# A change to a kernel

A Trainium2 kernel in raw Bass. Each change is traced through the code before it is run; then its result is given, and at the end why.

## The inputs

From the reference program:

~~~python
D_MODEL = 1024
BATCH = 1
SEQ = 512
DEPTH = 1
DEC_BATCH = 8
DEC_SEQ = 4
PAST_LEN = 4096
PAGE_SIZE = 128
RWKV_HEADS = 8
RWKV_HEAD_DIM = 64
RWKV_WIDTH = RWKV_HEADS * RWKV_HEAD_DIM
LORA_W = 64
LORA_A = 64
LORA_V = 32
LORA_G = 128
RWKV_SPLITS = (RWKV_WIDTH, 2 * RWKV_WIDTH, 3 * RWKV_WIDTH, 3 * RWKV_WIDTH + LORA_W, 3 * RWKV_WIDTH + LORA_W + LORA_A)
RWKV_COLS = 3 * RWKV_WIDTH + LORA_W + LORA_A + LORA_G
GN_EPS = RWKV_HEAD_DIM * 1e-5
CONV_WIDTH = 31
CONV_CH = 512
CONV_BUF = CONV_WIDTH - 1
N_MEM = 256
MEM_HEADS = 4
MEM_HEAD_DIM = 128
MEM_WIDTH = MEM_HEADS * MEM_HEAD_DIM
N_BRANCH = 3
OFF_GLU = RWKV_COLS
OFF_Q = OFF_GLU + 2 * CONV_CH
OFF_GATE = OFF_Q + MEM_WIDTH
IN_COLS = OFF_GATE + N_BRANCH * D_MODEL
N_EXPERTS = 128
TOP_K = 8
D_EXPERT = 256
D_SHARED = 256
ROUTED_SCALE = 2.5
MOE_BLOCK = 64
LN_EPS = 1e-5
ALPHA = (2 * DEPTH) ** 0.25
BETA = (8 * DEPTH) ** -0.25
kernel_name = 'rwkv7_conformer_memattn_moe_deepnorm_step'
~~~

The reference program's inputs, by name, type and shape:

~~~text
x_prompt: float32 [1, 512, 1024]
x_sample: float32 [8, 4, 1024]
state_wkv: float32 [1, 8, 8, 64, 64]
state_shift: float32 [1, 8, 1024]
state_conv: float32 [1, 8, 30, 512]
cache_mem_k: float32 [1, 8, 256, 4, 128]
cache_mem_v: float32 [1, 8, 256, 4, 128]
mem_prompt: float32 [1, 256, 1024]
w_in: float32 [1, 1024, 6400]
w_in_vmix: float32 [0, 1024, 32]
mu_shift: float32 [1, 1792]
mu_vmix: float32 [0, 32]
w0: float32 [1, 512]
w_up: float32 [1, 64, 512]
a0: float32 [1, 512]
a_up: float32 [1, 64, 512]
v0: float32 [0, 512]
v_up: float32 [0, 32, 512]
g_up: float32 [1, 128, 512]
k_k: float32 [1, 512]
k_a: float32 [1, 512]
r_k: float32 [1, 8, 64]
lnx_g: float32 [1, 512]
lnx_b: float32 [1, 512]
w_o_a: float32 [1, 512, 1024]
conv_w: float32 [1, 31, 512]
conv_b: float32 [1, 512]
cn_g: float32 [1, 512]
cn_b: float32 [1, 512]
w_o_b: float32 [1, 512, 1024]
w_mem_kv: float32 [1, 1024, 1024]
w_o_c: float32 [1, 512, 1024]
w_out: float32 [1, 1024, 1024]
ln1_g: float32 [1, 1024]
ln1_b: float32 [1, 1024]
ln2_g: float32 [1, 1024]
ln2_b: float32 [1, 1024]
w_router: float32 [1, 1024, 128]
b_router: float32 [1, 128]
w_e1: float32 [1, 128, 1024, 256]
w_e3: float32 [1, 128, 1024, 256]
w_e2: float32 [1, 128, 256, 1024]
w_s1: float32 [1, 1024, 256]
w_s3: float32 [1, 1024, 256]
w_s2: float32 [1, 256, 1024]
~~~

## The kernel

This version passes the check below. Parts that the changes do not touch are left out, as marked.

~~~python
from contextlib import ExitStack
import concourse.bass as bass
from concourse import mybir
F32 = mybir.dt.float32
U32 = mybir.dt.uint32
I32 = mybir.dt.int32
ALU = mybir.AluOpType
ACT = mybir.ActivationFunctionType
AX = mybir.AxisListType
ds = bass.ds
P = 128
D = 1024
KD = D // P
SEQ, BS, TS = 512, 8, 4
SB = TS + 1
NS = BS * SB
NT = SEQ + NS
HALF = NT // 2
W = 512
KW = W // P
HD = 64
CH = 64
# ... lines 23 to 32 left out
NE, TOPK, DE = 128, 8, 256
ALPHA = 2.0 ** 0.25
# ... lines 35 to 37 left out
ROUTED = 2.5
SLOTS = 64
FAR = 8192.0
TILES = [(i * P, P) for i in range(SEQ // P)] + [(SEQ, NS)]
NTT = len(TILES)
# ... lines 43 to 53 left out
O_RATE = O_PROJ + N_PROJ * PW
O_AGATE = O_RATE + KW * NT
O_OUTG = O_AGATE + KW * NT
O_KKEY = O_OUTG + KW * NT
# ... lines 58 to 63 left out
O_TOP = 38400
# ... lines 65 to 70 left out
        self.arena = self.sb("arena", [P, ARENA])
        self.ident = self.sb("ident", [P, P])
        self.fold = self.sb("fold", [P, HD])
        self.upper = self.sb("upper", [P, 2, P])
        self.lower = self.sb("lower", [P, P])
        self.ones = self.sb("ones", [P, P])
# ... lines 77 to 81 left out
        self.row = self.sb("row", [P, NTT])
        self.valid = self.sb("valid", [P, 1])
# ... lines 84 to 86 left out
        self.ps = [ctx.enter_context(nc.psum_tensor(f"bank{i}", [P, 512], F32)) for i in range(8)]
    def sb(self, name, shape, dt=F32):
        return self.ctx.enter_context(self.nc.sbuf_tensor(name, shape, dt))
    def sem(self, name):
        if name not in self.sems:
            self.sems[name] = self.nc.alloc_semaphore(name=name)
        return self.sems[name]
# ... lines 94 to 101 left out
    def at(self, offset, *shape):
        n = 1
        for s in shape:
            n *= s
        assert offset + n <= ARENA
        v = self.arena[:, offset:offset + n]
        if len(shape) == 2:
            return v.rearrange("p (a b) -> p a b", a=shape[0])
        if len(shape) == 3:
            return v.rearrange("p (a b c) -> p a b c", a=shape[0], b=shape[1])
        if len(shape) == 4:
            return v.rearrange("p (a b c d) -> p a b c d", a=shape[0], b=shape[1], c=shape[2])
        return v
def sample_cols(ap):
    return ap.rearrange("p (b s) -> p b s", s=SB)[:, :, 1:SB]
# ... lines 117 to 130 left out
    for i, (c0, n) in enumerate(TILES):
# ... lines 132 to 251 left out
O_SY = O_SV[1] - TS * HD // 2
O_SSTATE = O_WBUF + 1024
O_STMP = O_TOP + 2 * WEXP
# ... lines 255 to 276 left out
O_SQUARES = O_OUTG
O_LORA = O_BKEY
O_RESTART = O_LORA + 2 * W
O_NORM = O_RESTART + SEQ
assert O_NORM + NT <= O_EXT
O_SMALL = O_TMP + PW
# ... lines 283 to 296 left out
O_STATS = O_TMP1 + PW
# ... lines 298 to 303 left out
    i, rest = divmod(q - first, every)
    return i if rest == 0 and 0 <= i < count else None
def stage_front(nc, m, io):
# ... lines 307 to 321 left out
    small = m.at(O_SMALL, 32)
    one_mu, one_ka = small[:, 0:N_RWT], small[:, N_RWT:N_RWT + KW]
    stats, sstat = m.at(O_STATS, 16), m.at(O_STATS + 16, 4, BS)
# ... lines 325 to 327 left out
    up, down, before = m.at(O_UP, KW, SEQ), m.at(O_DOWN, KW, SEQ), cum
    squares, norm, restart = m.at(O_SQUARES, KW, NT), m.at(O_NORM, NT), m.at(O_RESTART, SEQ)
# ... lines 330 to 336 left out
    SCALE = float(P) ** -0.5
    sem = m.sem
# ... lines 339 to 347 left out
    with nc.Block() as block:
# ... lines 349 to 528 left out
            def scores(h):
                pe.wait_ge(sem("kT_ready"), 2)
                if h >= 1:
                    pe.wait_ge(sem("probsT_ready"), 2 * h)
                    if h == 2:
                        pe.wait_ge(s_gcop, 1)
                    else:
                        pe.wait_ge(s_lc, {1: 3, 3: 8}[h])
                for i in range(4):
                    mm = pe.matmul(m.ps[4 + i // 2][:, (i % 2) * NM:(i % 2 + 1) * NM], q_in[:, h, i * P:(i + 1) * P],
                                   kT[:, h, :], start=True, stop=True)
                mm.then_inc(sem("scores_done"), 1)
# ... lines 541 to 664 left out
        def _(act):
# ... lines 666 to 699 left out
            def attend(q):
# ... lines 701 to 726 left out
                if h is not None:
                    act.wait_ge(sem("maxima"), h + 1)
                    for i in range(4):
                        last = act.activation(probs[:, i, :], m.ps[4 + i // 2][:, (i % 2) * NM:(i % 2 + 1) * NM], ACT.Exp,
                                              bias=stats[:, i:i + 1], scale=SCALE, accum_out=stats[:, 8 + i:9 + i])
# ... lines 732 to 743 left out
            def prepare(q):
# ... lines 745 to 749 left out
                for g, (at, bank) in enumerate(LORA_AT):
                    if at == q:
                        j, out, vec = g // 2, (rate, agate)[g % 2], (V_W0, V_A0)[g % 2]
                        act.wait_ge(s_lora, g + 1)
                        for h, (a, b) in enumerate(halves):
                            last = act.activation(out[:, j, a:b], m.ps[bank + h][:, 0:HALF], ACT.Sigmoid,
                                                  bias=m.vec[:, vec + j:vec + j + 1])
# ... lines 757 to 799 left out
        def _(dve):
# ... lines 801 to 822 left out
            for j in range(KW):
                cols = sample_cols(conv[:, j, SEQ:NT])
# ... lines 825 to 960 left out
def wkv_programs(m, io):
# ... lines 962 to 965 left out
    up, down, before = m.at(O_UP, KW, SEQ), m.at(O_DOWN, KW, SEQ), m.at(O_BEFORE, KW, NT)
# ... lines 967 to 981 left out
    LEVELS = 6
    heads = [slice(h * HD, (h + 1) * HD) for h in range(2)]
    sem = m.sem
    s_bd, s_v = sem("chunk_vectors"), sem("chunk_values")
    s_gram, s_ma, s_mb = sem("gram"), sem("gram_masked"), sem("key_gram_masked")
    s_sq, s_na, s_r = sem("squared"), sem("squared_copied"), sem("inverse_grown")
    s_u, s_un, s_sa, s_sac = sem("rhs_done"), sem("rhs_copied"), sem("sa_done"), sem("sa_copied")
# ... lines 989 to 1004 left out
    sy, st, stmp = m.at(O_SY, TS, R32), m.at(O_SSTATE, R32, HD), m.at(O_STMP, 8, HD)
# ... lines 1006 to 1074 left out
    def tensor(pe):
        def product(out, w, x, **flags):
            for r in heads:
                mm = pe.matmul(out[r], w[r], x[r], **flags)
            return mm
        def chunk(n, u):
# ... lines 1081 to 1090 left out
            for lv in range(LEVELS):
                for p in range(KW):
# ... lines 1093 to 1103 left out
                    cols = 128 if lv < LEVELS - 2 else 64
# ... lines 1105 to 1130 left out
    def scalar(act):
        def values(n, u):
            act.activation(vvec[u], val[:, :, ds(n * CH, CH)], ACT.Copy).then_inc(s_v, 1)
        def chunk(n, u, more):
            if more:
                values(n + 1, 1 - u)
            for lv in range(LEVELS - 1):
                for p in range(KW):
                    act.wait_ge(s_sq, 24 * n + KW * lv + p + 1)
                    first = 1 if lv < LEVELS - 2 else 2
# ... lines 1141 to 1148 left out
            for p in range(KW):
                act.wait_ge(s_y, 4 * n + p + 1)
                act.activation(yout[:, p, ds(n * CH, CH)], b(p)[:, 0:64], ACT.Copy).then_inc(s_yc, 1)
# ... lines 1152 to 1155 left out
        act.activation(sout[0:HD].rearrange("p a b -> p (a b)"), m.ps[KW][0:HD, :], ACT.Copy).then_inc(sem("state_rows"), 1)
# ... lines 1157 to 1159 left out
    def vector(dve):
        def vectors(n, u):
            cols = ds(n * CH, CH)
# ... lines 1163 to 1165 left out
            dve.tensor_tensor(kvec[u], key[:, :, cols], up[:, :, cols], ALU.mult).then_inc(s_bd, 1)
        def chunk(n, u, more):
# ... lines 1168 to 1177 left out
            for lv in range(1, LEVELS):
                for p in range(KW):
                    if lv < LEVELS - 1:
                        dve.wait_ge(s_na, 20 * n + KW * lv + p + 1)
                    else:
                        dve.wait_ge(s_sq, 24 * n + KW * lv + p + 1)
# ... lines 1184 to 1188 left out
            for p in range(KW):
                dve.wait_ge(s_st, 4 * n + p + 1)
                dve.wait_ge(s_sa, 4 * n + p + 1)
# ... lines 1192 to 1205 left out
O_MERGED = O_KKEY
# ... lines 1207 to 1219 left out
def merge_programs(m, io):
# ... lines 1221 to 1227 left out
    merged = m.at(O_MERGED, KD, NT)
# ... lines 1229 to 1232 left out
    wout, ws = m.at(O_WOUT, KD, D), [m.at(o, KD, DE) for o in O_WS]
    w_in = io["w_in"][0].rearrange("(k p) n -> p k n", p=P)
    sem = m.sem
# ... lines 1236 to 1238 left out
    I = KD // 2
    halves = [slice(h * HALF, (h + 1) * HALF) for h in range(2)]
    prompt = [slice(h * SEQ // 2, (h + 1) * SEQ // 2) for h in range(2)]
    def sample_bank():
        return m.ps[0][:, 0:KW * NS].rearrange("p (j n) -> p j n", j=KW)
    def sync(sp):
# ... lines 1245 to 1251 left out
        for x in range(3):
# ... lines 1253 to 1255 left out
            if x == 1:
                w = io["w_out"][0].rearrange("(k p) n -> p k n", p=P)
                for k in range(0, KD, 4):
                    sp.dma_start(wout[:, k:k + 4, :], w[:, k:k + 4, :]).then_inc(sem("w_out_loaded"), 16)
            if x == 2:
                for y, name in enumerate(("w_s1", "w_s3")):
                    sp.dma_start(ws[y], io[name][0].rearrange("(k p) n -> p k n", p=P)).then_inc(sem("shared_loaded"), 16)
            with sp.Fori(1 if x == 0 else 0, I) as i:
# ... lines 1264 to 1269 stand in the diff
            pe.wait_ge(s_free, 8 * x + 2 * i + u + 1)
            for k in range(KD):
                for h in range(2):
                    mm = pe.matmul(m.ps[4 * u + h][:, 0:HALF], gw[u][:, k, :], xT[:, k, halves[h]],
                                   start=(k == 0), stop=(k == KD - 1))
            mm.then_inc(s_g, 1)
        def branch_product(x, i, u):
            for k in range(KW):
                for h in range(2):
                    mm = pe.matmul(m.ps[4 * u + 2 + h][:, 0:HALF], ow[u][:, k, :], order[x][2][:, k, halves[h]],
# ... lines 1280 to 1289 left out
        def channel_sums(src):
            for h in range(2):
                for j in range(KW):
                    mm = pe.matmul(m.ps[h][:, 0:HALF], m.ones[:, :], src[:, j, halves[h]], start=(j == 0), stop=(j == KW - 1))
# ... lines 1294 to 1336 left out
        pe.wait_ge(sem("rwkv_ready"), 1)
# ... lines 1338 to 1342 left out
    def scalar(act):
# ... lines 1344 to 1350 left out
        for i in range(I):
# ... lines 1352 to 1356 left out
            for h in range(2):
# ... lines 1358 to 1364 left out
                else:
                    for j in range(KW):
                        last = act.activation(ysq[:, j, prompt[h]], m.ps[2 * j + h][:, 0:SEQ // 2], ACT.Sqrt, scale=1.0 / HD,
                                              bias=m.eps[:, 0:1])
# ... lines 1369 to 1372 left out
        for j in range(KW):
            last = act.activation(conv[:, j, :], conv[:, j, :], ACT.Silu, scale=m.vec[:, V_CG + j:V_CG + j + 1],
                                  bias=m.vec[:, V_CBB + j:V_CBB + j + 1])
# ... lines 1376 to 1389 left out
    def vector(dve):
# ... lines 1391 to 1435 left out
        for i in range(I):
            for u in range(2):
# ... lines 1438 to 1456 left out
                if (i, u) == (3, 0):
# ... lines 1458 to 1462 left out
                    for j in range(KW):
                        finish(j, slice(SEQ, NT))
        dve.sem_inc(sem("rwkv_ready"), 1)
# ... lines 1466 to 1493 left out
O_WOUT = O_TOP
O_XROWS = O_PROJ + 8 * D
O_LNZ = O_XROWS + 2 * D
O_WS = (O_LNZ + 2 * D, O_RATE)
assert O_GTMP + NT <= O_WS[0] and O_WS[0] + KD * DE <= O_RATE
O_JUNK = O_RATE + KD * DE
O_WR = O_JUNK + D
O_BR = O_WR + D
O_MSTAT = O_BR + NE
O_SCORE = O_MSTAT + 64
O_WEXP = (O_TOP, O_TOP + WEXP, 0, WEXP)
AHEAD = 2
NEP = NE + 2 * AHEAD
O_PLACE = O_SCORE + NTT * NE
O_HT = O_MERGED + KD * NT
O_INFO = O_HT + KD * NT
O_LN = O_INFO + NTT * NEP * 3
# ... lines 1511 to 1543 stand in the diff
    sel, rest, picked = (m.at(O_ROUTE + x * NTT * NE, NTT, NE) for x in range(3))
    top8, small = m.at(O_ROUTE + 3 * NTT * NE, NTT, 8), m.at(O_ROUTE + 3 * NTT * NE + 8 * NTT, 32)
    rank, gated = m.at(O_JUNK, NTT, NE), m.at(O_WR, NTT, NE)
    xg, yg = m.at(O_XG, 2, D), m.at(O_YG, 2, D)
    xt, onehot = m.at(O_XTE, 2, KD, P), m.at(O_OH, 2, NTT, 2, SLOTS)
    hid, sil, hidT, gates = m.at(O_HE, DE), m.at(O_SE, DE), m.at(O_HTE, 2, P), m.at(O_GATES, 4)
    weights = [m.at(o, 3, 2 * D) for o in O_WEXP]
    w13 = [w[:, 0:2, :].rearrange("p x (c n) -> p x c n", c=KD) for w in weights]
    w2 = [w[:, 2, :].rearrange("p (c n) -> p c n", c=2) for w in weights]
    sem = m.sem
    s_pick, s_pos = sem("experts_picked"), sem("queue_places")
    s_z, s_mean, s_sq = sem("z_product"), sem("z_mean"), sem("z_squares")
    s_var, s_dev, s_h = sem("z_variance"), sem("z_deviation"), sem("h_rows_ready")
    s_ht0, s_hc0, s_rt, s_rc = sem("h_turned"), sem("h_turned_copied"), sem("router_done"), sem("router_copied")
    s_sh, s_ss, s_sa = sem("shared_hidden"), sem("shared_silu"), sem("shared_act")
    s_oh, s_slot, s_idx = sem("one_hot_ready"), sem("slots_found"), sem("slot_indices_ready")
    s_in = [sem(f"rows_gathered_{v}") for v in range(2)]
    s_out = [sem(f"rows_scattered_{v}") for v in range(2)]
# ... lines 1562 to 1564 left out
    s_yv, s_ya = sem("output_scaled_vector"), sem("output_scaled_scalar")
    s_w13 = [sem(f"expert_w13_{v}") for v in range(2)]
    s_w2 = [sem(f"expert_w2_{v}") for v in range(2)]
# ... lines 1568 to 1581 stand in the diff
            for i, (c0, n) in enumerate(TILES):
                if i == NTT - 1:
                    sp.wait_ge(s_z, NTT)
                    for e in (0, 1):
                        prefetch_expert(sp, m, io, e)
                sp.wait_ge(s_h, i + 1)
                sp.dma_start(io["h_rows"][c0:c0 + n, :], z[0:n, i % 2, :]).then_inc(sem(f"h_rows_out_{i % 2}"), 16)
            for x, name in enumerate(("ln2_g", "ln2_b")):
                sp.dma_start(lnp[:, x, :], io[name][0:1, :].to_broadcast([P, D])).then_inc(sem("ln2_loaded"), 16)
            count = rounds(sp)
            def load(r, done, v, e):
                sp.wait_ge(s_gu, NP * r + done + 1)
                for t in range(2):
                    load_w13(sp, m, io, e + t, 2 * v + t, s_w13[v])
                sp.wait_ge(s_y, NP * r + done + 1)
# ... lines 1597 to 1606 left out
            for i, (c0, n) in enumerate(TILES[:-1]):
                sp.dma_start(res[:, i, :], io["h_rows"][c0:c0 + n, :]).then_inc(sem("h_rows_back"), 16)
            for t in range(TS):
                sp.dma_start(res[t:BS * TS:TS, NTT - 1, :], io["h_rows"][SEQ + 1 + t:NT:SB, :]).then_inc(sem("h_rows_back"), 16)
            sp.dma_start(w2s, io["w_s2"][0].rearrange("(k p) n -> p k n", p=P)).then_inc(sem("shared_down_loaded"), 16)
        @block.gpsimd
        def _(pool):
            pool.memset(score[:, NTT - 1, :], 1.0).then_inc(sem("score_zeroed"), 1)
            for x, name in enumerate(("ln1_g", "ln1_b")):
                pool.dma_start(lnp[:, x, :], io[name][0:1, :].to_broadcast([P, D]))\
                    .then_inc(sem("ln1_loaded"), 16)
            for i, (c0, n) in enumerate(TILES):
                if i >= 2:
                    pool.wait_ge(s_mean, i - 1)
                if i < NTT - 1:
                    pool.dma_start(xr[:, i % 2, :], io["x_prompt"][0, c0:c0 + n, :]).then_inc(sem(f"x_again_{i}"), 16)
                else:
                    pool.dma_start(xr[0:NS:SB, i % 2, :], io["state_shift"][0]).then_inc(sem(f"x_again_{i}"), 16)
# ... lines 1625 to 1636 stand in the diff
                pool.sem_inc(sem("gathers_begun"), 1)
                pool.indirect_dma_start(xg[:, v, :], None, io["h_rows"][:, :],
                                        bass.IndirectOffsetOnAxis(ap=m.index[:, w, 0:1], axis=0),
                                        bounds_check=NT - 1, oob_is_err=False).then_inc(s_in[v], 16)
            pool.sem_inc(s_t, 2)
            for n in range(AHEAD):
                gather(n, n, n)
            count = rounds(pool)
            with pool.Fori(0, count) as r:
                with pool.Fori(0, NP // 4) as i:
                    for u in range(4):
                        n = 4 * i + u
                        gather(NP * r + n + AHEAD, u % 2, (u + AHEAD) % 4)
# ... lines 1650 to 1652 left out
                        pool.indirect_dma_start(io["routed_rows"][:, :],
                                                bass.IndirectOffsetOnAxis(ap=m.index[:, u, 1:2], axis=0),
                                                yg[:, u % 2, :], None,
# ... lines 1656 to 1670 stand in the diff
                if i >= 1:
                    pe.wait_ge(s_hc0, i)
                for k in range(KD):
                    mm = pe.transpose(m.ps[4 + k // 4][:, (k % 4) * n:(k % 4 + 1) * n], z[0:n, i % 2, k * P:(k + 1) * P],
                                      m.ident[0:n, 0:n])
                mm.then_inc(s_ht0, 1)
# ... lines 1677 to 1696 stand in the diff
                for i in range(NTT):
                    mm = pe.matmul(p_slot[:, 0:6], onehot[:, v, i].rearrange("p e s -> p (e s)"),
                                   info[:, i, ds(2 * n, 2), :].rearrange("p e x -> p (e x)"), start=(i == 0), stop=(i == NTT - 1))
                mm.then_inc(s_slot, 1)
            def turn(v):
# ... lines 1702 to 1737 stand in the diff
                with pe.Fori(0, NP // 2) as i:
                    for v in range(2):
                        n = 2 * i + v
# ... lines 1741 to 1753 left out
                        find_slots(NP * r + n + AHEAD, n + AHEAD, v)
# ... lines 1755 to 1761 left out
                                    mm = pe.matmul(p_y[h][t * S:(t + 1) * S, :], hidT[:, j, t * S:(t + 1) * S],
                                                   w2[2 * v + t][:, j, h * 512:(h + 1) * 512], start=(j == 0), stop=(j == 1))
# ... lines 1764 to 1769 stand in the diff
                for g in range(2):
# ... lines 1771 to 1798 stand in the diff
            with act.Fori(0, count) as r:
                with act.Fori(0, NP // 4) as i:
                    for u in range(4):
                        n = 4 * i + u
                        act.wait_ge(s_gu, NP * r + n + 1)
                        act.activation(sil, p_gu[:, 0:DE], ACT.Silu).then_inc(s_sil, 1)
                        copy_turned(NP * r + n + 1, 1 - u % 2)
                        act.wait_ge(s_y, NP * r + n + 1)
                        act.wait_ge(s_out[u % 2], (16 * NP // 2) * r + 32 * i + 16 * (u // 2) + 16)
                        act.activation(yg[:, u % 2, 512:D], p_y[1][:, :], ACT.Copy, scale=gates[:, u:u + 1]).then_inc(s_ya, 1)
        @block.vector
        def _(dve):
            slot5 = m.slot[:, 0:S].rearrange("p (a e s) -> p a e s", a=1, e=1).to_broadcast([P, NTT, 2, S])
            def one_hot(n, v):
                at = place[:, :, ds(2 * n, 2)].rearrange("p a (e o) -> p a e o", o=1).to_broadcast([P, NTT, 2, S])
                dve.tensor_tensor(onehot[:, v], slot5, at, ALU.is_equal).then_inc(s_oh, 1)
            def slots_out(g, w):
                dve.wait_ge(s_slot, g + 1)
                for t in range(2):
                    rows = slice(t * S, (t + 1) * S)
# ... lines 1819 to 1832 stand in the diff
                if i >= 2:
                    dve.wait_ge(sem(f"h_rows_out_{i % 2}"), 16 * (i // 2))
# ... lines 1835 to 1841 stand in the diff
                dve.drain()
# ... lines 1843 to 1918 stand in the diff
                    for u in range(4):
                        n = 4 * i + u
                        one_hot(n + AHEAD, u % 2)
                        dve.wait_ge(s_sil, NP * r + n + 1)
                        dve.tensor_tensor(hid, p_gu[:, DE:2 * DE], sil, ALU.mult).then_inc(s_hid, 1)
                        dve.wait_ge(s_ht, NP * r + n + 1)
                        dve.tensor_copy(hidT.rearrange("p j s -> p (j s)"), p_ht[:, 0:2 * P]).then_inc(s_hc, 1)
                        dve.wait_ge(s_out[u % 2], (16 * NP // 2) * r + 32 * i + 16 * (u // 2) + 16)
                        slots_out(NP * r + n + AHEAD, (u + AHEAD) % 4)
# ... lines 1928 to 1930 left out
                for v in range(2):
                    dve.wait_ge(s_out[v], (16 * NP // 2) * r + 16 * NP // 2 + 16)
                    dve.wait_ge(s_in[v], (16 * NP // 2) * r + 16 * NP // 2 + 16)
                dve.tensor_scalar(place, place, -float(S), None, ALU.add)
                dve.drain()
O_PART = (0, TOPK * D, O_TOP, O_SSAM + 2 * BS * TS, 0)
O_CSTAT = O_PLACE
assert 2 * TOPK * D <= O_RES and O_PART[3] + TOPK * D <= O_LN and O_CSTAT + 8 * NTT <= O_SACT and O_TOP + TOPK * D + D <= ARENA
RES_ROWS = [P] * (NTT - 1) + [BS * TS]
def stage_combine(nc, m, io):
    part, z = [m.at(o, TOPK, D) for o in O_PART], m.at(O_RES, NTT, D)
    lnp, stats = m.at(O_LN, 2, D), m.at(O_CSTAT, NTT, 8)
    ssam = m.at(O_SSAM, 2, BS * TS)
    sact, w2s, junk = m.at(O_SACT, 2, NT), m.at(O_W2S, 2, D), m.at(O_TOP + TOPK * D, D)
    sem = m.sem
    s_low, s_high, s_sum, s_sq, s_var, s_dev, s_y = (
        sem(f"final_{x}") for x in ("low_ranks", "high_ranks", "sum", "squares", "variance", "deviation", "rows"))
    def bank(i, h):
        return m.ps[2 * (i % 4) + h]
    with nc.Block() as block:
        @block.sync
        def _(sp):
            routed = io["routed_rows"].rearrange("(t k) d -> t k d", k=TOPK)
            for i, (c0, n) in enumerate(TILES[:-1]):
                for x in range(2):
                    sp.dma_start(part[i][:, 4 * x:4 * x + 4, :], routed[c0:c0 + n, 4 * x:4 * x + 4, :])\
# ... lines 1957 to 1963 left out
            for i, (c0, n) in enumerate(TILES):
                sp.wait_ge(s_y, i + 1)
                if i < NTT - 1:
                    sp.dma_start(io["out_y_p"][0, c0:c0 + n, :], z[:, i, :]).then_inc(sem("outputs_written"), 16)
# ... lines 1968 to 1971 left out
        def _(pe):
            pe.wait_ge(sem("shared_down_loaded"), 16)
            for i, n in enumerate(RES_ROWS):
                if i >= 4:
                    pe.wait_ge(s_sum, i - 3)
                for h in range(2):
                    cols = slice(h * 512, (h + 1) * 512)
# ... lines 1979 to 1982 left out
                for k in range(4):
                    for h in range(2):
                        cols = slice(h * 512, (h + 1) * 512)
# ... lines 1986 to 1988 left out
        def _(act):
            for i, n in enumerate(RES_ROWS):
                zi, st = z[0:n, i, :], stats[0:n, i, :]
                act.wait_ge(s_sum, i + 1)
                act.activation(junk[0:n, :], zi, ACT.Square, bias=st[:, 1:2], accum_out=st[:, 2:3]).then_inc(s_sq, 1)
                act.wait_ge(s_sq, i + 1)
                act.activation(st[:, 4:5], st[:, 2:3], ACT.Sqrt, scale=1.0 / D, bias=m.eps[0:n, 1:2]).then_inc(s_dev, 1)
                act.wait_ge(s_var, i + 1)
                act.activation(zi, zi, ACT.Identity, scale=st[:, 5:6], bias=st[:, 6:7]).then_inc(sem("final_normed"), 1)
        @block.vector
        def _(dve):
            def high(i, n):
                zi, rows = z[0:n, i, :], part[i][0:n, 4:8, :].rearrange("p k d -> p (k d)")
# ... lines 2002 to 2007 left out
            def total(i, n):
                zi, st = z[0:n, i, :], stats[0:n, i, :]
                dve.wait_ge(s_low, i + 1)
                dve.wait_ge(s_high, i + 1)
                for h in range(2):
                    cols = slice(h * 512, (h + 1) * 512)
# ... lines 2014 to 2018 left out
                dve.tensor_scalar(st[:, 1:2], st[:, 0:1], -1.0 / D, None, ALU.mult).then_inc(s_sum, 1)
            def scale(i, n):
                st = stats[0:n, i, :]
                dve.wait_ge(s_dev, i + 1)
                dve.reciprocal(st[:, 5:6], st[:, 4:5])
                dve.drain()
                dve.tensor_tensor(st[:, 6:7], st[:, 5:6], st[:, 1:2], ALU.mult).then_inc(s_var, 1)
            def affine(i, n):
                zi = z[0:n, i, :]
# ... lines 2028 to 2075 left out
def build(nc):
    io = {n: nc.dram_tensor(f"in_{n}", s, F32, kind="ExternalInput").ap() for n, s in SHAPES.items()}
# ... lines 2078 to 2080 left out
    io["h_rows"] = nc.dram_tensor("h_rows", (NT, D), F32, kind="Internal").ap()
# ... lines 2082 to 2099 left out
~~~

## The check

Each version is built for the chip and then run in the instruction-level simulator with its race detector on. The run must end, and the outputs must be finite and agree with the reference within bounds. A version can fail by a data race, a semaphore race, a deadlock, NaN or inf, wrong values, a read of memory that it has not written, or a refusal by the build. The simulator fills memory that was never written with NaN and refuses most reads of bytes that still belong to an earlier tile.

## Change 1, to the kernel above

~~~diff
--- before.py
+++ after.py
@@ -1264,6 +1264,9 @@
                 for u in range(2):
                     sp.wait_ge(s_o, 8 * x + 2 * i + u - 1)
                     load(x, u, 2 * i + u)
+        sp.wait_ge(sem("rwkv_ready"), 1)
+        sp.dma_start(m.at(O_WR, KD, NE), io["w_router"][0].rearrange("(k p) n -> p k n", p=P)).then_inc(sem("router_loaded"), 16)
+        sp.dma_start(m.at(O_BR, NE), io["b_router"][0:1, :].to_broadcast([P, NE])).then_inc(sem("router_bias_loaded"), 16)
     def tensor(pe):
         def gate_product(x, i, u):
             pe.wait_ge(sem(f"branch_weights_{u}"), 32 * I * x + 32 * i + 32)
@@ -1511,33 +1514,36 @@
 assert O_PLACE + NTT * NEP <= O_MERGED and O_LN + 2 * D <= O_TOP
 O_SACT = O_MERGED
 O_SSAM = O_SACT + 2 * NT
-O_ROUTE = O_SACT + 4 * NT
-assert O_ROUTE + 3 * NTT * NE + 8 * NTT + 32 <= O_HT
+O_SSIL = O_SSAM + 2 * BS * TS
+THIRD = NT // 3
+O_ROUTE = O_SSIL + 2 * THIRD
+O_COUNT = O_ROUTE + 3 * NTT * NE + 8 * NTT + 32
+assert O_COUNT + 5 * NE <= O_HT
 O_OH = O_TOP + 2 * WEXP
 O_GATES = O_OH + 2 * NTT * P
 assert O_GATES + 4 <= ARENA
 O_XG = 2 * WEXP
 O_XTE = O_XG + 2 * D
 assert O_XTE + 2 * KD * P <= O_WS[0]
-O_YG = O_HT
+O_YG = O_ROUTE
 O_HE = O_YG + 2 * D
 O_SE = O_HE + DE
 O_HTE = O_SE + DE
-assert O_HTE + DE <= O_INFO
+assert O_HTE + DE <= O_HT
 O_RES = O_XTE + 2 * KD * P
 O_W2S = O_RES + NTT * D
 assert O_W2S + 2 * D <= O_PLACE
 ABSENT = 4096.0
 MAX_ROUNDS = (BS * TS + SEQ + SLOTS - 1) // SLOTS
 NP = NE // 2
-SHARED_BANKS = ((7, 3), (1, 2), (7, 3), (1, 2))
-SHARED_GROUPS = ((0, 0), (1, 0), (0, 1), (1, 1))
+EARLY_GROUPS = ((0, 0, 3), (0, 1, 7))
 def stage_mix_experts(nc, m, io):
     merged, hT = m.at(O_MERGED, KD, NT), m.at(O_HT, KD, NT)
     wout, xr, z = m.at(O_WOUT, KD, D), m.at(O_XROWS, 2, D), m.at(O_LNZ, 2, D)
     lnp, junk, wr = m.at(O_LN, 2, D), m.at(O_JUNK, D), m.at(O_WR, KD, NE)
     ws = [m.at(o, KD, DE) for o in O_WS]
-    sact, ssil = m.at(O_SACT, 2, NT), m.at(O_SACT + 2 * NT, 2, NT)
+    sact, ssil = m.at(O_SACT, 2, NT), m.at(O_SSIL, 2, THIRD)
+    counts = m.at(O_COUNT, 5, NE)
     ssam = m.at(O_SSAM, 2, BS * TS)
     stats, score = m.at(O_MSTAT, NTT, 8), m.at(O_SCORE, NTT, NE)
     place, info, bias = m.at(O_PLACE, NTT, NEP), m.at(O_INFO, NTT, NEP, 3), m.at(O_BR, NE)
@@ -1568,14 +1574,16 @@
     s_rounds = sem("rounds_known")
     S = SLOTS
     p_slot, p_turn, p_gu, p_ht, p_y = m.ps[0], m.ps[1:3], m.ps[3], m.ps[4], m.ps[5:7]
+    def z_bank(i, h):
+        n = TILES[i][1]
+        at = HD * h if n <= HD else 0
+        return m.ps[2 * (i % 2) + h][at:at + n, :]
     def rounds(eng):
         eng.wait_ge(s_rounds, 1)
         return eng.value_load(m.rounds[0:1, 0:1], min_val=1, max_val=MAX_ROUNDS)
     with nc.Block() as block:
         @block.sync
         def _(sp):
-            sp.dma_start(wr, io["w_router"][0].rearrange("(k p) n -> p k n", p=P)).then_inc(sem("router_loaded"), 16)
-            sp.dma_start(bias, io["b_router"][0:1, :].to_broadcast([P, NE])).then_inc(sem("router_bias_loaded"), 16)
             sp.wait_ge(sem("x_again_1"), 16)
             for e in (2, 3):
                 prefetch_expert(sp, m, io, e)
@@ -1625,12 +1633,13 @@
                     for t in range(TS):
                         pool.dma_start(xr[1 + t:NS:SB, i % 2, :], io["x_sample"][:, t, :]).then_inc(sem(f"x_again_{i}"), 16)
             pool.wait_ge(s_mean, NTT)
+            pool.wait_ge(sem("h_rows_out_0"), 32)
+            for v in range(2):
+                pool.dma_start(xg[:, v, :], io["x_prompt"][0, 0:P, :]).then_inc(s_out[v], 16)
+            for v in range(2):
+                pool.wait_ge(s_out[v], 16)
             pool.wait_ge(sem("h_rows_out_0"), 48)
             pool.wait_ge(sem("h_rows_out_1"), 32)
-            for v in range(2):
-                pool.dma_start(xg[:, v, :], io["h_rows"][0:P, :]).then_inc(s_out[v], 16)
-            for v in range(2):
-                pool.wait_ge(s_out[v], 16)
             def gather(g, v, w):
                 pool.wait_ge(s_idx, g + 2)
                 pool.wait_ge(s_t, g + 1)
@@ -1656,15 +1665,16 @@
                                                 bounds_check=NT * TOPK - 1, oob_is_err=False).then_inc(s_out[u % 2], 16)
         @block.tensor
         def _(pe):
-            def product(i):
+            def product(i, ks):
                 c0, n = TILES[i]
-                if i >= 2:
+                if i >= 2 and ks[0] == 0:
                     pe.wait_ge(s_mean, i - 1)
-                for k in range(KD):
+                for k in ks:
                     for h in range(2):
-                        mm = pe.matmul(m.ps[2 * (i % 2) + h][0:n, :], merged[:, k, c0:c0 + n],
-                                       wout[:, k, h * 512:(h + 1) * 512], start=(k == 0), stop=(k == KD - 1))
-                mm.then_inc(s_z, 1)
+                        mm = pe.matmul(z_bank(i, h), merged[:, k, c0:c0 + n], wout[:, k, h * 512:(h + 1) * 512],
+                                       start=(k == 0), stop=(k == KD - 1))
+                if ks[-1] == KD - 1:
+                    mm.then_inc(s_z, 1)
             def turn_h(i):
                 c0, n = TILES[i]
                 pe.wait_ge(s_h, i + 1)
@@ -1677,20 +1687,25 @@
             def route(i):
                 c0, n = TILES[i]
                 pe.wait_ge(s_hc0, i + 1)
-                if i >= 1:
-                    pe.wait_ge(s_rc, i)
+                if i >= 2:
+                    pe.wait_ge(s_rc, i - 1)
                 for k in range(KD):
-                    mm = pe.matmul(m.ps[6][0:n, 0:NE], hT[:, k, c0:c0 + n], wr[:, k, :], start=(k == 0), stop=(k == KD - 1))
+                    mm = pe.matmul(m.ps[6 + i % 2][0:n, 0:NE], hT[:, k, c0:c0 + n], wr[:, k, :], start=(k == 0), stop=(k == KD - 1))
                 mm.then_inc(s_rt, 1)
-            def shared(g):
-                j, h = SHARED_GROUPS[g]
-                if g >= 2:
-                    pe.wait_ge(s_sa, g - 1)
-                for x in range(2):
-                    for k in range(KD):
-                        mm = pe.matmul(m.ps[SHARED_BANKS[g][x]][:, 0:HALF], ws[x][:, k, j * P:(j + 1) * P],
-                                       hT[:, k, h * HALF:(h + 1) * HALF], start=(k == 0), stop=(k == KD - 1))
-                mm.then_inc(s_sh, 1)
+            def shared_half(x, j, cols, bank):
+                for k in range(KD):
+                    mm = pe.matmul(m.ps[bank][:, x * THIRD:(x + 1) * THIRD], ws[x][:, k, j * P:(j + 1) * P], hT[:, k, cols],
+                                   start=(k == 0), stop=(k == KD - 1))
+                return mm
+            def shared(x, g):
+                j, third, bank = EARLY_GROUPS[g]
+                mm = shared_half(x, j, slice(third * THIRD, (third + 1) * THIRD), bank)
+                if x == 1:
+                    mm.then_inc(s_sh, 1)
+            def shared_late(j, cols, done):
+                pe.wait_ge(s_sa, done)
+                shared_half(0, j, cols, 7)
+                shared_half(1, j, cols, 7).then_inc(s_sh, 1)
             def find_slots(g, n, v):
                 pe.wait_ge(s_oh, g + 1)
                 pe.wait_ge(s_idx, g + 1)
@@ -1702,36 +1717,42 @@
                 for c in range(KD):
                     mm = pe.transpose(p_turn[c // 4][:, (c % 4) * P:(c % 4 + 1) * P], xg[:, v, c::KD], m.ident[:, :])
                 mm.then_inc(s_t, 1)
+            first, second = range(KD // 2), range(KD // 2, KD)
             pe.wait_ge(sem("w_out_loaded"), 32)
+            product(0, range(KD))
+            product(1, range(KD))
+            turn_h(0)
             pe.wait_ge(sem("router_loaded"), 16)
-            product(0)
-            for i in range(NTT):
-                if i + 1 < NTT:
-                    product(i + 1)
-                else:
-                    pe.wait_ge(sem("shared_loaded"), 32)
-                    pe.wait_ge(s_mean, NTT - 1)
-                    shared(0)
-                turn_h(i)
-                route(i)
+            for i in range(2, NTT):
+                product(i, first)
+                route(i - 2)
+                product(i, second)
+                turn_h(i - 1)
+            route(NTT - 2)
+            turn_h(NTT - 1)
+            route(NTT - 1)
+            pe.wait_ge(s_hc0, NTT)
+            pe.wait_ge(s_pick, 4)
+            pe.matmul(m.ps[4][:, :], m.upper[:, 0, :], picked[:, 0:4, :].rearrange("p a n -> p (a n)"), start=True, stop=False)
+            pe.matmul(m.ps[4][:, :], m.ones[:, :], counts[:, 0:4, :].rearrange("p a n -> p (a n)"), start=False, stop=True)\
+              .then_inc(s_pos, 1)
+            pe.wait_ge(s_pick, NTT)
+            pe.matmul(m.ps[5][:, 0:NE], m.upper[:, 0, :], picked[:, 4, :], start=True, stop=False)
+            pe.matmul(m.ps[5][:, 0:NE], m.ones[:, :], counts[:, 4, :], start=False, stop=True)
+            pe.matmul(m.ps[5][:, NE:2 * NE], m.ones[:, :], counts[:, 4, :], start=True, stop=False)
+            pe.matmul(m.ps[5][:, NE:2 * NE], m.ones[:, :], picked[:, 4, :], start=False, stop=True).then_inc(s_pos, 1)
+            pe.wait_ge(sem("shared_loaded"), 32)
             pe.wait_ge(s_mean, NTT)
-            shared(1)
-            pe.wait_ge(s_pick, 1)
-            pe.wait_ge(s_rc, NTT)
-            for i in range(NTT):
-                out = m.ps[4 + i // 4][:, (i % 4) * NE:(i % 4 + 1) * NE]
-                for k in range(i):
-                    pe.matmul(out, m.ones[:, :], picked[:, k, :], start=(k == 0), stop=False)
-                pe.matmul(out, m.upper[:, 0, :], picked[:, i, :], start=(i == 0), stop=True)
-            for k in range(NTT):
-                mm = pe.matmul(m.ps[6][:, 0:NE], m.ones[:, :], picked[:, k, :], start=(k == 0), stop=(k == NTT - 1))
-            mm.then_inc(s_pos, 1)
-            shared(2)
-            for n in range(AHEAD):
-                find_slots(n, n, n)
-            shared(3)
+            shared(0, 0)
+            find_slots(0, 0, 0)
+            shared(1, 0)
+            find_slots(1, 1, 1)
+            pe.wait_ge(s_rc, NTT - 1)
+            shared(0, 1)
+            shared(1, 1)
+            for g, (j, third) in enumerate(((0, 2), (1, 0), (1, 1), (1, 2))):
+                shared_late(j, slice(third * THIRD, (third + 1) * THIRD), 2 + g)
             count = rounds(pe)
-            pe.wait_ge(s_sa, 4)
             pe.wait_ge(s_in[0], 16)
             turn(0)
             with pe.Fori(0, count) as r:
@@ -1764,6 +1785,15 @@
                         mm.then_inc(s_y, 1)
         @block.scalar
         def _(act):
+            def square(i):
+                n = TILES[i][1]
+                act.wait_ge(s_mean, i + 1)
+                act.activation(junk[0:n, :], z[0:n, i % 2, :], ACT.Square, bias=stats[0:n, i, 3:4], accum_out=stats[0:n, i, 4:5])\
+                   .then_inc(s_sq, 1)
+            def root(i):
+                n = TILES[i][1]
+                act.wait_ge(s_var, i + 1)
+                act.activation(stats[0:n, i, 6:7], stats[0:n, i, 5:6], ACT.Sqrt).then_inc(s_dev, 1)
             def copy_h(i):
                 c0, n = TILES[i]
                 act.wait_ge(s_ht0, i + 1)
@@ -1771,28 +1801,37 @@
                     last = act.activation(hT[:, 4 * g:4 * g + 4, c0:c0 + n],
                                           m.ps[4 + g][:, 0:4 * n].rearrange("p (k n) -> p k n", k=4), ACT.Copy)
                 last.then_inc(s_hc0, 1)
+            def scores(i):
+                n = TILES[i][1]
                 act.wait_ge(s_rt, i + 1)
-                act.activation(score[0:n, i, :], m.ps[6][0:n, 0:NE], ACT.Copy).then_inc(s_rc, 1)
+                act.activation(score[0:n, i, :], m.ps[6 + i % 2][0:n, 0:NE], ACT.Sigmoid).then_inc(s_rc, 1)
             def copy_turned(g, v):
                 act.wait_ge(s_t, g + 3)
                 for x in range(2):
                     last = act.activation(xt[:, v, 4 * x:4 * x + 4, :], p_turn[x][:, :].rearrange("p (c s) -> p c s", c=4), ACT.Copy)
                 last.then_inc(s_xt, 1)
-            act.wait_ge(sem("score_zeroed"), 1)
-            for i, (c0, n) in enumerate(TILES):
-                act.wait_ge(s_mean, i + 1)
-                act.activation(junk[0:n, :], z[0:n, i % 2, :], ACT.Square, bias=stats[0:n, i, 3:4], accum_out=stats[0:n, i, 4:5])\
-                   .then_inc(s_sq, 1)
-                act.wait_ge(s_var, i + 1)
-                act.activation(stats[0:n, i, 6:7], stats[0:n, i, 5:6], ACT.Sqrt).then_inc(s_dev, 1)
-                copy_h(i)
-            act.drain()
-            for i, (c0, n) in enumerate(TILES):
-                last = act.activation(score[0:n, i, :], score[0:n, i, :], ACT.Sigmoid)
-            last.then_inc(sem("scores_ready"), 1)
-            for g, (j, h) in enumerate(SHARED_GROUPS):
+            for i in range(NTT):
+                if i == NTT - 1:
+                    scores(i - 2)
+                square(i)
+                if i < NTT - 1:
+                    if i >= 1:
+                        copy_h(i - 1)
+                    root(i)
+                    if i >= 2:
+                        scores(i - 2)
+                else:
+                    root(i)
+                    copy_h(i - 1)
+            scores(NTT - 2)
+            copy_h(NTT - 1)
+            scores(NTT - 1)
+            def shared_gate(g, bank):
                 act.wait_ge(s_sh, g + 1)
-                act.activation(ssil[:, j, h * HALF:(h + 1) * HALF], m.ps[SHARED_BANKS[g][0]][:, 0:HALF], ACT.Silu).then_inc(s_ss, 1)
+                act.activation(ssil[:, g % 2, :], m.ps[bank][:, 0:THIRD], ACT.Silu).then_inc(s_ss, 1)
+            shared_gate(0, 3)
+            for g in range(1, 6):
+                shared_gate(g, 7)
             act.sem_inc(s_ya, 1)
             copy_turned(0, 0)
             count = rounds(act)
@@ -1819,14 +1858,14 @@
                     dve.tensor_copy(gates[rows, w:w + 1], p_slot[rows, 3 * t + 2:3 * t + 3])
                     last = dve.tensor_scalar(m.index[rows, w, :], p_slot[rows, 3 * t:3 * t + 2], FAR, None, ALU.add)
                 last.then_inc(s_idx, 1)
-            def shared_product(g):
-                j, h = SHARED_GROUPS[g]
-                cols = slice(h * HALF, (h + 1) * HALF)
+            def shared_product(g, j, cols, bank):
                 dve.wait_ge(s_ss, g + 1)
-                dve.wait_ge(s_sh, g + 1)
-                dve.tensor_tensor(sact[:, j, cols], m.ps[SHARED_BANKS[g][1]][:, 0:HALF], ssil[:, j, cols], ALU.mult).then_inc(s_sa, 1)
-            dve.wait_ge(sem("ln1_loaded"), 32)
-            for i, (c0, n) in enumerate(TILES):
+                dve.tensor_tensor(sact[:, j, cols], m.ps[bank][:, THIRD:2 * THIRD], ssil[:, g % 2, :], ALU.mult).then_inc(s_sa, 1)
+            def third(x):
+                return slice(x * THIRD, (x + 1) * THIRD)
+            den, scale, rows8 = small[:, 0:NTT], small[:, 8:8 + NTT], small[:, 16:16 + NTT]
+            def norm(i):
+                n = TILES[i][1]
                 x, zi, st = xr[0:n, i % 2, :], z[0:n, i % 2, :], stats[0:n, i, :]
                 dve.wait_ge(s_z, i + 1)
                 dve.wait_ge(sem(f"x_again_{i}"), 16 if i < NTT - 1 else 16 * (1 + TS))
@@ -1835,7 +1874,7 @@
                     dve.wait_ge(s_ht0, i - 1)
                 for h in range(2):
                     cols = slice(h * 512, (h + 1) * 512)
-                    dve.scalar_tensor_tensor(out=zi[:, cols], in0=x[:, cols], scalar=ALPHA, in1=m.ps[2 * (i % 2) + h][0:n, :],
+                    dve.scalar_tensor_tensor(out=zi[:, cols], in0=x[:, cols], scalar=ALPHA, in1=z_bank(i, h),
                                              op0=ALU.mult, op1=ALU.add, accum_out=st[:, h:h + 1])
                 dve.drain()
                 dve.tensor_tensor(st[:, 2:3], st[:, 0:1], st[:, 1:2], ALU.add)
@@ -1843,76 +1882,92 @@
                 dve.tensor_scalar(st[:, 3:4], st[:, 2:3], -1.0 / D, None, ALU.mult).then_inc(s_mean, 1)
                 dve.wait_ge(s_sq, i + 1)
                 dve.tensor_scalar(st[:, 5:6], st[:, 4:5], 1.0 / D, LN_EPS, ALU.mult, ALU.add).then_inc(s_var, 1)
+                dve.scalar_tensor_tensor(out=zi, in0=zi, scalar=st[:, 3:4], in1=lnp[0:n, 0, :], op0=ALU.add, op1=ALU.mult)
                 dve.wait_ge(s_dev, i + 1)
                 dve.reciprocal(st[:, 7:8], st[:, 6:7])
                 dve.drain()
-                dve.tensor_scalar(zi, zi, st[:, 3:4], st[:, 7:8], ALU.add, ALU.mult)
-                dve.drain()
-                dve.tensor_tensor(zi, zi, lnp[0:n, 0, :], ALU.mult)
-                dve.drain()
-                dve.tensor_tensor(zi, zi, lnp[0:n, 1, :], ALU.add).then_inc(s_h, 1)
+                dve.scalar_tensor_tensor(out=zi, in0=zi, scalar=st[:, 7:8], in1=lnp[0:n, 1, :], op0=ALU.mult, op1=ALU.add)\
+                   .then_inc(s_h, 1)
+            def pick(i):
+                dve.wait_ge(s_rc, i + 1)
+                dve.tensor_tensor(sel[:, i, :], score[:, i, :], bias, ALU.add)
+                dve.drain()
+                dve.max(top8[:, i, :], sel[:, i, :])
+                dve.drain()
+                dve.match_replace(rest[:, i, :], top8[:, i, :], sel[:, i, :], -1e30)
+                dve.drain()
+                if i < NTT - 1:
+                    dve.tensor_tensor(picked[:, i, :], rest[:, i, :], sel[:, i, :], ALU.not_equal)
+                    dve.drain()
+                    dve.tensor_tensor(counts[:, i + 1, :], counts[:, i, :], picked[:, i, :], ALU.add).then_inc(s_pick, 1)
+                else:
+                    dve.tensor_tensor(picked[:, i, :], rest[:, i, :], sel[:, i, :], ALU.not_equal)
+                    dve.drain()
+                    dve.tensor_scalar(picked[:, i, :], picked[:, i, :], m.valid[:, 0:1], None, ALU.mult).then_inc(s_pick, 1)
+                dve.drain()
+            def weigh(i):
+                dve.scalar_tensor_tensor(out=gated[:, i, :], in0=picked[:, i, :], scalar=1.0, in1=score[:, i, :],
+                                         op0=ALU.mult, op1=ALU.mult, accum_out=den[:, i:i + 1])
+                dve.tensor_tensor_scan(rank[:, i, :], m.ones[:, :], picked[:, i, :], 0.0, ALU.mult, ALU.add)
+                dve.tensor_scalar(rest[:, i, :], picked[:, i, :], -ABSENT, ABSENT, ALU.mult, ALU.add)
+                dve.drain()
+                dve.tensor_scalar(den[:, i:i + 1], den[:, i:i + 1], 1e-30, 1.0 / ROUTED, ALU.max, ALU.mult)
+                dve.tensor_scalar(info[:, i, 0:NE, 1], rank[:, i, :], rows8[:, i:i + 1], None, ALU.add)
+                dve.drain()
+                dve.reciprocal(scale[:, i:i + 1], den[:, i:i + 1])
+                dve.drain()
+                dve.tensor_scalar(info[:, i, 0:NE, 2], gated[:, i, :], scale[:, i:i + 1], None, ALU.mult)
+            dve.memset(counts[:, 0, :], 0.0)
+            dve.tensor_scalar(rows8, m.row[:, :], float(TOPK), -1.0 - FAR, ALU.mult, ALU.add)
+            for i in range(NTT):
+                dve.tensor_scalar(info[:, i, 0:NE, 0], m.ones[:, :], m.row[:, i:i + 1], -FAR, ALU.mult, ALU.add)
+            dve.wait_ge(sem("score_zeroed"), 1)
+            dve.wait_ge(sem("ln1_loaded"), 32)
+            dve.wait_ge(sem("router_bias_loaded"), 16)
+            norm(0)
+            norm(1)
+            for i in range(2, NTT):
+                if i == NTT - 1:
+                    pick(i - 2)
+                    weigh(i - 2)
+                norm(i)
+                if i < NTT - 1:
+                    pick(i - 2)
+                    weigh(i - 2)
             dve.sem_inc(s_yv, 1)
             dve.sem_inc(s_idx, 1)
-            dve.wait_ge(sem("scores_ready"), 1)
-            dve.wait_ge(sem("router_bias_loaded"), 16)
-            for i in range(NTT):
-                dve.tensor_tensor(sel[:, i, :], score[:, i, :], bias, ALU.add)
-            dve.drain()
-            for i in range(NTT):
-                dve.max(top8[:, i, :], sel[:, i, :])
-            dve.drain()
-            for i in range(NTT):
-                dve.match_replace(rest[:, i, :], top8[:, i, :], sel[:, i, :], -1e30)
-            dve.drain()
-            dve.tensor_tensor(picked, rest, sel, ALU.not_equal)
-            dve.drain()
-            dve.tensor_scalar(picked[:, NTT - 1, :], picked[:, NTT - 1, :], m.valid[:, 0:1], None, ALU.mult).then_inc(s_pick, 1)
-            dve.drain()
-            dve.tensor_tensor(gated, picked, score, ALU.mult)
-            shared_product(0)
-            for i in range(NTT):
-                dve.tensor_tensor_scan(rank[:, i, :], m.ones[:, :], picked[:, i, :], 0.0, ALU.mult, ALU.add)
-            dve.drain()
-            den, scale = small[:, 0:NTT], small[:, 8:8 + NTT]
-            dve.tensor_reduce(den, gated, AX.X, ALU.add)
-            dve.drain()
-            dve.tensor_scalar(den, den, 1e-30, 1.0 / ROUTED, ALU.max, ALU.mult)
-            dve.drain()
-            dve.reciprocal(scale, den)
-            dve.drain()
-            rows8 = small[:, 16:16 + NTT]
-            dve.tensor_scalar(rows8, m.row[:, :], float(TOPK), -1.0 - FAR, ALU.mult, ALU.add)
-            dve.drain()
-            for i in range(NTT):
-                dve.tensor_scalar(info[:, i, 0:NE, 0], m.ones[:, :], m.row[:, i:i + 1], -FAR, ALU.mult, ALU.add)
-                dve.tensor_scalar(info[:, i, 0:NE, 1], rank[:, i, :], rows8[:, i:i + 1], None, ALU.add)
-                dve.tensor_scalar(info[:, i, 0:NE, 2], gated[:, i, :], scale[:, i:i + 1], None, ALU.mult)
-            dve.tensor_scalar(rest, picked, -ABSENT, ABSENT, ALU.mult, ALU.add)
-            dve.drain()
-            dve.tensor_copy(info[:, :, NE:NEP, :], info[:, :, 0:NEP - NE, :])
-            shared_product(1)
+            pick(NTT - 2)
+            weigh(NTT - 2)
+            pick(NTT - 1)
+            weigh(NTT - 1)
             dve.wait_ge(s_pos, 1)
             dve.tensor_tensor(place[:, 0:4, 0:NE], m.ps[4][:, :].rearrange("p (a n) -> p a n", a=4), rest[:, 0:4, :], ALU.add)
+            dve.wait_ge(s_pos, 2)
             dve.tensor_tensor(place[:, 4, 0:NE], m.ps[5][:, 0:NE], rest[:, 4, :], ALU.add)
             dve.drain()
-            for n in range(AHEAD):
-                one_hot(n, n)
+            one_hot(0, 0)
+            dve.tensor_copy(info[:, :, NE:NEP, :], info[:, :, 0:NEP - NE, :])
+            one_hot(1, 1)
+            slots_out(0, 0)
+            most, more = small[:, 24:25], small[:, 25:26]
+            dve.tensor_reduce(most, m.ps[5][:, NE:2 * NE], AX.X, ALU.max)
             dve.tensor_scalar(place[:, :, NE:NEP], place[:, :, 0:NEP - NE], -float(S), None, ALU.add)
-            most, more = small[:, 24:25], small[:, 25:26]
-            dve.tensor_reduce(most, m.ps[6][:, 0:NE], AX.X, ALU.max)
             dve.drain()
             dve.tensor_scalar(top8[:, 0, 0:MAX_ROUNDS - 1], m.slot[:, 1:MAX_ROUNDS], float(SLOTS), most, ALU.mult, ALU.is_lt)
             dve.drain()
             dve.tensor_reduce(more, top8[:, 0, 0:MAX_ROUNDS - 1], AX.X, ALU.add)
             dve.drain()
             dve.tensor_scalar(m.rounds[:, :], more, 1.0, None, ALU.add).then_inc(s_rounds, 1)
-            shared_product(2)
-            for n in range(AHEAD):
-                slots_out(n, n)
-            shared_product(3)
-            dve.drain()
-            for j in range(2):
-                dve.tensor_copy(ssam[:, j, :].rearrange("p (b t) -> p b t", b=BS), sample_cols(sact[:, j, SEQ:NT]))
+            slots_out(1, 1)
+            shared_product(0, 0, third(0), 3)
+            shared_product(1, 0, third(1), 7)
+            for g, (j, x) in enumerate(((0, 2), (1, 0), (1, 1), (1, 2))):
+                shared_product(2 + g, j, third(x), 7)
+            def shared_samples():
+                dve.drain()
+                for j in range(2):
+                    dve.tensor_copy(ssam[:, j, :].rearrange("p (b t) -> p b t", b=BS), sample_cols(sact[:, j, SEQ:NT]))
+            shared_samples()
             count = rounds(dve)
             with dve.Fori(0, count) as r:
                 with dve.Fori(0, NP // 4) as i:
~~~

### Trace

1. The diff, in order.
 - Merge stage: the sync queue waits `rwkv_ready`, then loads router weights at `O_WR` and bias at `O_BR`. The old loads at the next stage's start go.
 - Layout: `O_SSIL`, `THIRD`, `O_ROUTE`, `O_COUNT`, `O_YG` and the asserts; new `counts`, and `ssil` becomes two slots.
 - `z_bank`: the last tile's second half goes to partitions 64 up.
 - Pool: `xg` filler loads come from `x_prompt` after `h_rows_out_0` reaches 32.
 - Tensor: split `product`, `route` alternating banks 6 and 7, prefix sums through `counts`, shared expert in thirds.
 - Scalar: `square`, `root`, `copy_h`, `scores` interleaved, Sigmoid read straight from PSUM.
 - Vector: fused norm, and per-tile `pick` and `weigh` interleaved with `norm`; `counts`, `rows8` and info column 0 written at the start.

2. Sizes. NT = 512 + 40 = 552, THIRD = 184, and two thirds are 368 fp32 columns, inside the 512 of one bank. Relative to `O_MERGED`: `sact` 0..1104, `ssam` 1104..1168, `ssil` 1168..1536, `O_ROUTE` = 1536. Three [5,128] arrays take 1920, then `top8` 40 and `small` 32, so `O_COUNT` = 3528 and ends at 4168. `O_HT` is at 4416. The asserts hold. For `O_YG` the sum is 1536 + 2048 + 256 + 256 + 256 = 4352, also below 4416.

3. Do the loads moved into the merge stage have a safe target? `O_WR` = `O_RATE` + 2048 + 1024, so weights and bias cover `O_RATE` + 3072..4224, inside the old `agate` range of 2208..4416. The wait on `rwkv_ready` orders the load after the vector queue's RWKV finishing. Whether merge code uses that range later stands in lines left out, so this does not decide.

4. Does the order of queues cycle? With tile 4: tensor runs product(4, first) after `s_mean` 3, then route(2), which needs `s_hc0` 3 and `s_rc` 1. Scalar gives copy_h(2) in trip i = 3 and scores(0) in trip i = 2. Scalar's trip 4 does scores(2) before square(4); vector's trip 4 does pick(2) before norm(4). Route(2) needs neither square(4) nor norm(4). norm(4) waits `s_ht0` 3, given by turn_h(2) in tensor trip 3. No cycle appears. At the tail, `s_pick` 4 comes from pick(3) after scores(3), and route(3) precedes that wait on the tensor queue.

5. Is `z_bank` legal? For n = 40, half 0 is bank 0, rows 0:40, and half 1 is bank 1, rows 64:104. The start partition 64 matches a column tile. The vector's `in0` is SBUF at partition 0 and `in1` is PSUM; the hang rule of the Trainium skill's VectorE page concerns two SBUF inputs in different quadrants, which this is not.

6. Prefix groups in bank 5: the first pair stops before the pair at NE:2*NE starts. The second `start` clears bits of the bank, but the first group has finished accumulating, so its data stays. The bank 4 group is opened after `s_hc0` 5, so copy_h has drained it. This closes.

7. Who owns the bytes under `counts` while tensor still works? `merged = m.at(O_MERGED, KD, NT)` is the stationary operand of `product`, in this same block: `merged[:, k, c0:c0 + n]` for all eight k and all five tiles. The vector queue starts with `dve.memset(counts[:, 0, :], 0.0)`. The range is 3528..3656. Block k = 6 of `merged` starts at 6 * 552 = 3312, so these are columns 216..343 of k = 6. Product(1) reads columns 128..255 and product(2) reads 256..383. Both overlap the memset.

8. Is there an order between them? Before the memset, the vector queue has no wait in its new code; the waits on `score_zeroed`, `ln1_loaded` and `router_bias_loaded` come after it, and none of those comes from tensor. The first one tied to product is `s_z` inside norm(0). Tensor waits only `w_out_loaded` before product(0) and product(1). So write and read are unordered, and the architecture page of the Trainium skill says engines run in parallel unless a semaphore stands between them. `rows8` has the same fault: `small` is at 1536 + 1960 = 3496, `small[:, 16:21]` is 3512..3517, k = 6 columns 200..204, in tile 1.

9. Could `merged` be dead by then? It is not: product(0) itself begins in this block, and the old code wrote the route area only after the whole norm loop, whose `s_z` waits covered every product. The removed structure held that order; the new interleaving drops it.

10. Middle trip: pick(0) runs after norm(2), so `s_z` is at least 3. It writes `sel[:, 0, :]` at 1536..1664. Block k = 2 is 1104..1656, so this reaches columns 432..551 of k = 2 and columns 0..7 of k = 3. Product(3) reads columns 384..511 and product(4) reads 512..551. Nothing in pick(0) waits for `s_z` 4 or 5; `s_rc` 1 covers route(0), but neither product(3) nor product(4). Another unordered pair.

11. `weigh` has overlaps too. `gated = m.at(O_WR, NTT, NE)` shares its start with `wr = m.at(O_WR, KD, NE)`. weigh(0) writes `gated[:, 0, :]`, the bytes of `wr[:, 0, :]`, after norm(2), while route(1) to route(4) still read `wr`. weigh(0) waits only for the first scores. `rank` at `O_JUNK` likewise meets `junk`, which scalar's square(3) and square(4) write. The last `route` reading `wr` comes long after weigh(0), so values would be damaged as well.

12. Other changes, briefly. The filler load into `xg` waits `s_mean` 5, and the counts 32 then 48 on `h_rows_out_0` are ordered, since the vector writes tile 4 only after 32. `ssil` slot reuse at g + 2 passes through `s_sa`, because shared_late waits `s_sa` 2 + g before raising `s_sh`. These hold.

13. Weighing: the memset of `counts` on top of `merged` is unordered with product(1) and product(2) on every schedule and stands at the very start of the block, before any numeric comparison could fail. The pick/product and weigh/route overlaps follow. Wrong outputs would also result, but the race detector should meet the unordered accesses first. The forecast is a data race in SBUF.

Verdict before the run: it fails with a data race (chance of passing: 3 in 100).

### Result

The version failed with a data race.

~~~text
RaceCondition: Single-core race (core 0)
READ(arena) without proper synchronization with prior op WRITE(arena) which is DVE instruction #786, but this READ is only synchronized with DVE instructions through #785.
Prior Instruction I-8152 : DVE Memset out=[dt.float32@arena_set+28946:[[51976, 128], [1, 128]]] mode=Const constant=0 
Current Instruction I-7461 :  PE Matmult out=[dt.float32@bank2_set:[[512, 128], [1, 512]]] in=[dt.float32@arena_set+44544:[[51976, 128], [1, 512]], dt.float32@arena_set+28858:[[51976, 128], [1, 128]]] start_tensor_calc=False stop_tensor_calc=False tile_size=(128, 128) tile_position=(0, 0) 
~~~

## Trying a fix

Step 7 found this. In the message the memset at 28946 is `counts[:, 0, :]`; the matmul's input at 28858 is `merged[:, 6, 128:256]`, product(1) into bank2. Steps 10 and 11 name the same slip. The early scratch needs bytes nobody else still uses.

~~~diff
--- before.py
+++ after.py
@@ -1517,8 +1517,8 @@
 O_SSIL = O_SSAM + 2 * BS * TS
 THIRD = NT // 3
-O_ROUTE = O_SSIL + 2 * THIRD
-O_COUNT = O_ROUTE + 3 * NTT * NE + 8 * NTT + 32
-assert O_COUNT + 5 * NE <= O_HT
+O_ROUTE = O_PLACE + NTT * NEP
+assert O_ROUTE + NTT * NE + 8 * NTT + 32 <= O_SACT
 O_OH = O_TOP + 2 * WEXP
+O_COUNT = O_OH + NTT * NE
 O_GATES = O_OH + 2 * NTT * P
 assert O_GATES + 4 <= ARENA
@@ -1526,5 +1526,5 @@
 O_XTE = O_XG + 2 * D
 assert O_XTE + 2 * KD * P <= O_WS[0]
-O_YG = O_ROUTE
+O_YG = O_SSIL + 2 * THIRD
 O_HE = O_YG + 2 * D
 O_SE = O_HE + DE
@@ -1548,7 +1548,7 @@
     stats, score = m.at(O_MSTAT, NTT, 8), m.at(O_SCORE, NTT, NE)
     place, info, bias = m.at(O_PLACE, NTT, NEP), m.at(O_INFO, NTT, NEP, 3), m.at(O_BR, NE)
-    sel, rest, picked = (m.at(O_ROUTE + x * NTT * NE, NTT, NE) for x in range(3))
-    top8, small = m.at(O_ROUTE + 3 * NTT * NE, NTT, 8), m.at(O_ROUTE + 3 * NTT * NE + 8 * NTT, 32)
-    rank, gated = m.at(O_JUNK, NTT, NE), m.at(O_WR, NTT, NE)
+    sel, rest, picked = (m.at(o, NTT, NE) for o in (O_PLACE, O_ROUTE, O_OH))
+    top8, small = m.at(O_ROUTE + NTT * NE, NTT, 8), m.at(O_ROUTE + NTT * NE + 8 * NTT, 32)
+    rank, gated = sel, score
     xg, yg = m.at(O_XG, 2, D), m.at(O_YG, 2, D)
     xt, onehot = m.at(O_XTE, 2, KD, P), m.at(O_OH, 2, NTT, 2, SLOTS)
~~~

`rest`, `top8` and `small` take 712 of the 1036 columns between `place` and `merged`. `picked` and `counts` fill the 1280 of `onehot`, first written after `s_pos` 2. `sel` and `rank` precede `place` in its bytes; `gated` overwrites `score` in place. Thus `merged`, `wr` and `junk` stay untouched. The risk is a late DMA from an earlier stage, likely none, or a fault hidden in the reordered queues; passing is likelier than not. Chance of passing: 76 in 100.

The patched version passed the check.

The pass bears out the placement. The patch cures the fault: it adds no wait, keeps the interleaving and the `counts` prefix, and separates the bytes. It gives up only spare copies: `gated` now overwrites `score` and `rank` overwrites `sel`, both after their last other use. No late DMA showed, though "likely none" rested on left-out lines. The three hunks ran together, and the patched version was not run on a chip.

## Why change 1 failed

The deciding rule is the Trainium skill's architecture page: engines run in parallel and synchronize only through semaphores. Before the change, the vector queue wrote this area only after the norm loop, whose `s_z` waits covered every product.

A chip would be harmed even where an order exists. `product(2, second)` runs after the wait on `s_mean` 1, which norm(0) raises after the memset, so tile 2 would read zeros in k = 6, columns 256..343.

The trace in hindsight. The forecast was right; steps 7 and 8 decided it.

Step 13 is false in "unordered with product(1) and product(2)": product(2) waits `s_mean` 1, raised by norm(0) after the memset, so it is ordered and reads zeros. Of these two, only product(1) races with the memset.

Step 11 is false in "`rank` at `O_JUNK` likewise meets `junk`" as a conflict: square(3) waits `s_mean` 4, raised after weigh(0), and norm(3) waits `s_sq` 4 before weigh(1). The same pair of waits orders square(4) between weigh(2) and weigh(3).

The `sel` overlap of step 10 and the `gated` overlap of step 11 hold in the code, but the run stopped before either was reported. The patched version has neither. Step 3 left the moved router loads open; the patched version keeps them and passed.

To carry over. When work on one engine is moved earlier, compare the bytes of each scratch buffer with every operand that other engines still use. Where they overlap, find the semaphore wait that puts the new write after the last old use, or move the buffer to bytes that are free.
